# A change to a kernel

A Trainium2 kernel in Tile for eight cores. Each change is traced through the code before it is run; then its result is given, and at the end why.

## The inputs

From the reference program:

~~~python
D_MODEL = 1024
BATCH = 1
SEQ = 512
DEPTH = 2
GRID_W = 64
ROPE_THETA = 10000.0
Q_BLOCK = 128
EPS = 1e-6
N_MIXERS = 2
N_MEM = 256
MEM_HEADS = 4
MEM_HEAD_DIM = 128
MEM_W = MEM_HEADS * MEM_HEAD_DIM
MLA_HEADS = 8
MLA_Q_RANK = 384
MLA_KV_RANK = 256
MLA_NOPE = 128
MLA_ROPE = 64
MLA_V = 128
MLA_IN_W = MLA_Q_RANK + MLA_KV_RANK + MLA_ROPE
GQA_HEADS = 8
GQA_KV_HEADS = 2
GQA_HEAD_DIM = 128
GQA_Q_W = GQA_HEADS * GQA_HEAD_DIM
GQA_KV_W = GQA_KV_HEADS * GQA_HEAD_DIM
GQA_IN_W = GQA_Q_W + 2 * GQA_KV_W
MIX_W = MLA_HEADS * MLA_V + MEM_W
D_FF = -(-8 * D_MODEL // (3 * 256)) * 256
kernel_name = "hybrid_mla_gqa_memory_encoder"
_drawn_inputs = setup_float32
def setup_float32(seed: int = 0) -> dict:
    key = jax.random.key(0)
    ks = iter(jax.random.split(key, 32))
    n_mla = (DEPTH + 1) // 2
    n_gqa = DEPTH // 2
    def w(shape, fan_in):
        return jax.random.normal(next(ks), shape, jnp.float32) * (fan_in ** -0.5)
    def gain(shape):
        return 1.0 + 0.05 * jax.random.normal(next(ks), shape, jnp.float32)
    return {
        "x": jax.random.normal(next(ks), (BATCH, SEQ, D_MODEL), jnp.float32),
        "mem": jax.random.normal(next(ks), (BATCH, N_MEM, D_MODEL), jnp.float32),
        "mem_norm": gain((D_MODEL,)),
        "norm_mix": gain((DEPTH, D_MODEL)),
        "norm_ffn": gain((DEPTH, D_MODEL)),
        "w_out": w((DEPTH, MIX_W, D_MODEL), MIX_W),
        "w_mem_kv": w((DEPTH, D_MODEL, 2 * MEM_W), D_MODEL),
        "memq_norm": gain((DEPTH, MEM_HEAD_DIM)),
        "memk_norm": gain((DEPTH, MEM_HEAD_DIM)),
        "w_gate_up": w((DEPTH, D_MODEL, 2 * D_FF), D_MODEL),
        "w_down": w((DEPTH, D_FF, D_MODEL), D_FF),
        "mla_w_in": w((n_mla, D_MODEL, MLA_IN_W + MEM_W), D_MODEL),
        "mla_q_a_norm": gain((n_mla, MLA_Q_RANK)),
        "mla_w_q_b": w((n_mla, MLA_Q_RANK, MLA_HEADS * (MLA_NOPE + MLA_ROPE)), MLA_Q_RANK),
        "mla_kv_a_norm": gain((n_mla, MLA_KV_RANK)),
        "mla_w_kv_b": w((n_mla, MLA_KV_RANK, MLA_HEADS * (MLA_NOPE + MLA_V)), MLA_KV_RANK),
        "mla_q_norm": gain((n_mla, MLA_NOPE + MLA_ROPE)),
        "mla_k_norm": gain((n_mla, MLA_NOPE + MLA_ROPE)),
        "gqa_w_in": w((n_gqa, D_MODEL, GQA_IN_W + MEM_W), D_MODEL),
        "gqa_q_norm": gain((n_gqa, GQA_HEAD_DIM)),
        "gqa_k_norm": gain((n_gqa, GQA_HEAD_DIM)),
    }
def setup_float32(seed=0):
    import zlib
    import numpy as np
    out = dict(_drawn_inputs(seed))
    spreads = {}
    factors = {'mem_norm': 8.0,
     'norm_mix': 5.588,
     'memq_norm': 8.0,
     'memk_norm': 8.0,
     'mla_q_a_norm': 8.0,
     'mla_kv_a_norm': 8.0,
     'mla_q_norm': 8.0,
     'mla_k_norm': 8.0,
     'gqa_q_norm': 8.0,
     'gqa_k_norm': 8.0}
    for name, (base, spread) in spreads.items():
        noise = np.random.default_rng([zlib.crc32(name.encode()), seed]).standard_normal(out[name].shape)
        drawn = base * np.exp(spread * noise) if base else spread * noise
        out[name] = __import__('jax').numpy.asarray(drawn.astype(out[name].dtype))
    for name, factor in factors.items():
        out[name] = (out[name] * factor).astype(out[name].dtype)
    return out
def setup_inputs():
    return {k: jnp.asarray(v).astype(jnp.bfloat16) for k, v in setup_float32(0).items()}
~~~

## The kernel

This version passes the check below. Parts that the changes do not touch are left out, as marked.

~~~python
import numpy as np
import concourse.bass as bass
from concourse import mybir
from concourse.masks import make_identity
ALL = ("core_a", "core_b", "hbm")
F32 = mybir.dt.float32
F32R = mybir.dt.float32r
F16 = mybir.dt.float16
BF = mybir.dt.bfloat16
I32 = mybir.dt.int32
A = mybir.AluOpType
ACT = mybir.ActivationFunctionType
# ... lines 13 to 23 left out
for _tag, _names in {
    "A": "allcq allp0 allp1", "B": "mhl allsa", "Bh": "mg32 allh0 allh1", "C": "kq part0 part1 allsb", "E": "wm0 tab1",
    "F": "memt wm1", "G": "allkv acts0 payk acts1", "H": "sqk sqk1", "I": "sqq allkv1", "J": "xg0 qpt sqq1",
    "K": "allmq allr0 allr1", "N": "xT0 x2_0 x2_1", "O": "x1_0 x1_1", "sqx": "sqx0 sqx1 sq1", "xh": "xh0 xh1 xg1",
    "cat": "cat0 cat1", "rf": "rf0 rf1", "r2": "rd0 rd1", "vf": "vf0 vf1", "ao": "ao0 ao1", "xo": "xo tg fina",
    "xhl": "xhl finb", "tc_": "sqc t1_1", "tm": "tm_a paymq payq1", "tq": "tq t1_0", "allk": "allk allq1", "vt": "vt0 vt1",
    "q1": "t2_0 t2_1", "cg32": "cg32 k1", "x3b": "sqkm x3b",
# ... lines 31 to 33 left out
def _rope_tables(dim):
    pos = np.arange(512)
    row, col = (pos // 64).astype(np.float32), (pos % 64).astype(np.float32)
    ad = dim // 2
    inv = np.float32(10000.0) ** (-np.arange(0, ad, 2, dtype=np.float32) / np.float32(ad))
    ar, ac = row[:, None] * inv, col[:, None] * inv
    c = np.concatenate([np.cos(ar), np.cos(ar), np.cos(ac), np.cos(ac)], 1)
    s = np.concatenate([-np.sin(ar), np.sin(ar), -np.sin(ac), np.sin(ac)], 1)
    return c.T.astype(np.float32), s.T.astype(np.float32)
def _partner(d, w):
    return d ^ w
def kernel(tc, ins, outs):
    nc = tc.nc
    V, S, P, T = nc.vector, nc.scalar, nc.gpsimd, nc.tensor
    pid = nc.sync.partition_id()
    cm, sm = _rope_tables(64)
    cg, sg = _rope_tables(128)
    d_mla = nc.inline_tensor(np.concatenate([cm, sm], 0), name="rope_mla")
# ... lines 52 to 56 left out
    d_perm = nc.inline_tensor(perm, name="perms")
    d_mask = nc.inline_tensor(
        np.repeat(np.stack([np.arange(8) < 4, np.arange(8) >= 4], 1).astype(np.float32)[:, None], 128, 1), name="halves")
    with tc.sbuf_pool(name="w", bufs=1) as wp, tc.sbuf_pool(name="a", bufs=1) as ap, \
         tc.sbuf_pool(name="r", bufs=2) as rp, tc.psum_pool(name="ps", bufs=8) as pp:
        def psum(dt=F32):
            n = 512 if dt == F32 else 1024
            return pp.tile([128, n], dt, name="ps", tag="ps")
        def sb(shape, dt, name):
            return ap.tile(shape, dt, name=name, tag=SHARE.get(name, name))
        def bc(ap2, n):
            return ap2.unsqueeze(2).to_broadcast([ap2.shape[0], ap2.shape[1], n])
        def mid(ap2, n):
            return ap2.unsqueeze(1).to_broadcast([ap2.shape[0], n, ap2.shape[1]])
# ... lines 71 to 126 stand in the diff
        V.tensor_copy(out=idb[:], in_=id32[:])
        idh = sb([128, 128], F16, "idh")
        V.tensor_copy(out=idh[:], in_=id32[:])
        onesb = sb([128, 128], BF, "onesb")
        V.memset(onesb[:], 1.0)
        onesr = sb([128, 128], F32R, "onesr")
        V.tensor_copy(out=onesr[:], in_=onesb[:])
        Mdup = sb([128, 128], F32, "Mdup")
# ... lines 135 to 141 stand in the diff
            shp = list(v.shape)
            ti = rp.tile(shp, I32, name="rs_i")
            V.tensor_scalar(out=ti[:], in0=v.bitcast(I32), scalar1=1, scalar2=None, op0=A.logical_shift_right)
            V.tensor_scalar(out=out.bitcast(I32), in0=ti[:], scalar1=-1, scalar2=0x5F3759DF, op0=A.mult, op1=A.add)
            t = rp.tile(shp, F32, name="rs_t")
            for _ in range(2):
                V.tensor_mul(out=t[:], in0=out, in1=out)
                V.scalar_tensor_tensor(out=t[:], in0=t[:], scalar=-0.5, in1=v, op0=A.mult, op1=A.mult)
                V.scalar_tensor_tensor(out=out, in0=t[:], scalar=1.5, in1=out, op0=A.add, op1=A.mult)
        def collective(n, *dsts):
            return tc.collective(replica_groups=GROUPS, shared_outs=list(dsts), sems=n)
        def send(cc, i, dst, src_, pattern, kind="repeat"):
            inc = cc.remote_dma_broadcast_einops(dst, src_, remote_sem=cc.sems[i], **{kind: pattern})
# ... lines 155 to 162 stand in the diff
        def mem_in(mt):
# ... lines 164 to 189 stand in the diff
            for mt in range(2):
                T.matmul(misc[:, 256 + mt * 2:258 + mt * 2], lhsT=sqkm[:, mt * 128:mt * 128 + 128], rhs=onesr[:, 0:2], start=True, stop=True)
            vs = sb([128, 4], F32, f"vs{l}")
            V.tensor_scalar(out=vs[:, 0:2], in0=msm[:], scalar1=EPS, scalar2=None, op0=A.mult)
            V.scalar_tensor_tensor(out=vs[:, 0:2], in0=misc[:, 256:260].rearrange("p (b two) -> p b two", two=2)[:, :, 0], scalar=1.0 / 128,
                                   in1=vs[:, 0:2], op0=A.mult, op1=A.add)
            V.tensor_copy(out=vs[:, 2:4], in_=msm[:])
# ... lines 197 to 199 left out
        def mem_k_scale(l, ps, misc, rs, kdt):
            rkm = spread(rs[:, 0:2], 2, misc)
            rks = rp.tile([128, 256], F32, name="rks", bufs=1)
            S.copy(out=rks[:], in_=rkm)
# ... lines 204 to 206 left out
        def mem_vs(l, ps, rs):
            vm = sb([128, 2, 128], F16, f"vm{l}")
            for mt in range(2):
                S.mul(out=vm[:, mt], in_=ps[:, 256 + mt * 128:384 + mt * 128], mul=rs[:, 2 + mt:3 + mt])
            return vm
        def spread(cols, n, ps=None):
            hl = rp.tile([128, 2, n], BF, name=f"sprd{n}")
            V.tensor_copy(out=hl[:, 0], in_=cols)
            V.tensor_sub(out=hl[:, 1], in0=cols, in1=hl[:, 0])
            ps = psum() if ps is None else ps
            for t in range(n):
                for i in range(2):
                    T.matmul(ps[:, t * 128:(t + 1) * 128], lhsT=hl[:, i, t:t + 1].to_broadcast([128, 128]), rhs=idb[:],
                             start=(i == 0), stop=(i == 1))
            return ps[:, 0:n * 128]
        def mem_s(m):
            m["s"] = psum()
            for b in range(2):
                T.matmul(m["s"][:, b * 256:(b + 1) * 256], lhsT=m["q"][:, b * 128:(b + 1) * 128], rhs=m["k"][:], start=True, stop=True)
        def mem_head(m):
# ... lines 227 to 231 left out
            pe = m["pe"] = rp.tile([128, 512], F16, name="pe")
# ... lines 233 to 235 left out
        def mem_prob(m):
# ... lines 237 to 239 left out
            pr = m["p"] = rp.tile([128, 512], F16, name="pr")
            for b in range(2):
                V.tensor_scalar(out=pr[:, b * 256:(b + 1) * 256], in0=pe[:, b * 256:(b + 1) * 256], scalar1=rc[:, b:b + 1], scalar2=None, op0=A.mult)
        def mem_values(m, ao):
            pr, vm = m["p"], m["v"]
            tp = psum(F16)
            for j in range(4):
                T.transpose(tp[:, j * 128:(j + 1) * 128], pr[:, j * 128:(j + 1) * 128], idh[:])
            pt = rp.tile([128, 4, 128], F16, name="pt")
            V.tensor_copy(out=pt[:].rearrange("p a b -> p (a b)"), in_=tp[:, 0:512])
            po = psum()
            for b in range(2):
                for mt in range(2):
# ... lines 253 to 299 stand in the diff
        cc = cc_.__enter__()
        if True:
            pkv = psum()
# ... lines 303 to 335 stand in the diff
            for k in range(8):
                T.matmul(st[:, 132:134], lhsT=sqx0[:, k].rearrange("p a t -> p (a t)"), rhs=onesb[:, 0:2], start=(k == 0), stop=(k == 7))
            T.matmul(st[:, 64:128], lhsT=onesr[:], rhs=sqp[:], start=True, stop=True)
            for j in range(5):
                c = 128 if j < 2 else 130
                T.matmul(st[:, c:c + 2], lhsT=sqc[:, j].rearrange("p a t -> p (a t)"), rhs=onesr[:, 0:2],
                         start=(j in (0, 2)), stop=(j in (1, 4)))
            T.matmul(pk[:, 64:128], lhsT=Mdup[:], rhs=kt[:], start=True, stop=True)
# ... lines 344 to 350 left out
            V.tensor_scalar(out=v65[:, 65:66], in0=st[:, 130:131], scalar1=1.0 / 384, scalar2=e2[:], op0=A.mult, op1=A.add)
            r65 = sb([128, 66], F32, "r65")
            rsqrt(r65[:], v65[:])
            V.tensor_scalar(out=pay2[:, 64:66], in0=v65[:, 65:66].to_broadcast([128, 2]), scalar1=EPS, scalar2=None, op0=A.mult)
            V.tensor_scalar(out=pay2[:, 66:67], in0=v65[:, 64:65], scalar1=EPS, scalar2=None, op0=A.mult)
            V.tensor_copy(out=pay2[:, 67:68], in_=r65[:, 64:65])
# ... lines 357 to 365 stand in the diff
            wo = wp.tile([128, 12, 1024], BF, name=f"wout{l}", tag="W1")
            so = ins["w_out"][l].rearrange("(k p) n -> p k n", p=128)
            gate(wo[0:1, 0:12:4, 0], src_[:, 0:3])
            for k in (8, 0, 4):
                dma(out=wo[:, k:k + 4, :], in_=so[:, k:k + 4, :])
            return wo
        def load_gu(l, src_):
            wg = wp.tile([128, 8, 2, 352], BF, name=f"wgu{l}")
            sg_ = ins["w_gate_up"][l].rearrange("(k p) n -> p k n", p=128)
            gate(wg[0:1, 0, 0:2, 0], src_[:, 0:2])
            for h in range(2):
                dma(out=wg[:, :, h, :], in_=sg_[:, :, bass.ds(pid * 352 + h * 2816, 352)])
            return wg
        def load_dn(l, src_):
            wd = wp.tile([128, 3, 1024], BF, name=f"wdn{l}")
            gate(wd[0:1, 0:3:2, 0], src_[:, 0:2])
            dma(out=wd[:, 0:2, :], in_=ins["w_down"][l, 0:256].rearrange("(k p) n -> p k n", p=128))
            dma(out=wd[0:96, 2, :], in_=ins["w_down"][l, 256:352])
# ... lines 384 to 397 stand in the diff
                for i, s_ in enumerate(srcs):
                    o = (t * n + i) * 2
                    T.matmul(ps[:, o:o + 2], lhsT=s_[:, t * 128:(t + 1) * 128], rhs=onesr[:, 0:2], start=True, stop=True)
            return ps[:, 0:8 * n].rearrange("p (t i two) -> p t i two", t=4, i=n)[:, :, :, 0]
        def scales(r, n, name, d):
            sc = sb([128, 2, n], F32, name)
            for i, sgn in enumerate((1.0, -1.0)):
                V.tensor_scalar(out=sc[:, i], in0=r, scalar1=sgn * d ** -0.5, scalar2=None, op0=A.mult)
            return sc
        def mem_q_send0():
            pm = psum()
            for b in range(4):
                proj0(pm, b, 768 + b * 128)
            paymq = sb([128, 8, 64], F32, "paymq")
            for i in range(2):
                S.mul(out=paymq[:, i * 4:i * 4 + 4], in_=pm[:, 0:256].rearrange("p (h t) -> p h t", h=4), mul=hm[:, i:i + 1])
            send(cc, 3, allmq[:], paymq[:], "R p S t -> S p R t", "rearrange")
            cc_.__exit__(None, None, None)
        mem0 = {}
        pkn, pvv, pqn, pqp = psum(), psum(), psum(), psum()
        wide(pkn, wkv, 2, 0, allkv)
        sqk = sb([128, 512], F32R, "sqk")
# ... lines 420 to 428 stand in the diff
        wide(pqp, wq, 3, 128, allcq)
        S.activation(out=sqq[:, 1], in_=pqp[:], func=ACT.Square)
        qpt = sb([128, 512], F32, "qpt")
        V.tensor_mul(out=qpt[:], in0=pqp[:], in1=tq[:])
        kq = sb([128, 4, 512], F32R, "kq")
        kT, qT, qpT, kpT = (kq[:, i, :] for i in range(4))
        S.copy(out=qT, in_=pqn[:])
        est = sb([128, 4, 6], F32, "est")
# ... lines 437 to 453 stand in the diff
        V.tensor_mul(out=rr[:, 4:8], in0=rr[:, 4:8], in1=vst[:, :, 0])
        rkp = spread(rr[:, 0:4], 4)
        rhp = spread(rr[:, 4:8], 4)
# ... lines 457 to 468 stand in the diff
        V.tensor_add(out=mem0["q"][:].rearrange("p (r t) -> p r t", r=4), in0=allmq[:, 0:4], in1=allmq[:, 4:8])
        sqm0 = sb([128, 256], F32R, "sqm")
        S.activation(out=sqm0[:], in_=mem0["q"][:], func=ACT.Square)
        def mem_q_scale(m, l, misc, sq, e_ap):
            for b in range(2):
                T.matmul(misc[:, 320 + b * 2:322 + b * 2], lhsT=sq[:, b * 128:(b + 1) * 128], rhs=onesr[:, 0:2], start=True, stop=True)
            v = sb([128, 2], F32, "vmq")
            V.tensor_scalar(out=v[:], in0=e_ap[:, 0:2], scalar1=hm[:, 0:1], scalar2=None, op0=A.mult)
            V.scalar_tensor_tensor(out=v[:], in0=e_ap[:, 2:4], scalar=hm[:, 1:2], in1=v[:], op0=A.mult, op1=A.add)
            V.scalar_tensor_tensor(out=v[:], in0=misc[:, 320:324].rearrange("p (b two) -> p b two", two=2)[:, :, 0], scalar=1.0 / 128,
                                   in1=v[:], op0=A.mult, op1=A.add)
            r = sb([128, 2], F32, "rmq")
            rsqrt(r[:], v[:])
# ... lines 482 to 488 stand in the diff
            pss, prs, pts = [], [], []
            po = None
            def hook(*key):
                for f in fill.get(key, ()):
                    f(ao)
            for t in range(4):
                ps = psum()
# ... lines 496 to 498 left out
            def head(t):
# ... lines 500 to 504 left out
                pe = rp.tile([128, 512], F16, name="pe")
                S.activation(out=pe[:], in_=pss[t][:], func=ACT.Exp, bias=nb[:], scale=sc[:, 0, t:t + 1], accum_out=sm_[:])
                prs.append((pe, sm_))
            def norm(t):
# ... lines 509 to 511 left out
                pr = rp.tile([128, 512], F16, name="pr")
                V.tensor_scalar(out=pr[:], in0=pe[:], scalar1=rc[:], scalar2=None, op0=A.mult)
                tp = psum(F16)
                for j in range(4):
                    T.transpose(tp[:, j * 128:(j + 1) * 128], pr[:, j * 128:(j + 1) * 128], idh[:])
                pt = rp.tile([128, 4, 128], F16, name="pt")
                eng = S.copy if t % 2 else V.tensor_copy
                eng(out=pt[:].rearrange("p a b -> p (a b)"), in_=tp[:, 0:512])
                pts.append(pt)
            def value(t):
                for j in range(4):
                    T.matmul(po[:, t * 128:(t + 1) * 128], lhsT=vt[:, j, :], rhs=pts[t][:, j, :], start=(j == 0), stop=(j == 3))
            for i in range(6):
# ... lines 525 to 530 left out
                if i >= 2:
                    if po is None:
                        po = psum()
                    value(i - 2)
            S.copy(out=ao[:, 0:4, 0], in_=po[:, 0:256].rearrange("p (s t) -> p s t", s=4))
            V.tensor_copy(out=ao[:, 4:8, 0], in_=po[:, 256:512].rearrange("p (s t) -> p s t", s=4))
            return ao
        def scores0(t, ps):
            T.matmul(ps[:], lhsT=qpT[:, t * 128:(t + 1) * 128], rhs=kpT, start=True, stop=False)
            T.matmul(ps[:], lhsT=qT[:, t * 128:(t + 1) * 128], rhs=kT, start=False, stop=True)
        def post(l, ao, xT, wo, wgu, wdn, finish, after_r, after_p):
            g = ("ffn", l)
# ... lines 543 to 546 left out
            allr = sb([128, 8, 64], F32, f"allr{l}")
            r = sb([128, 64], F32, f"rf{l}")
            rd = sb([128, 64], F32, f"rd{l}")
            cat = sb([128, 2, 8, 64], F16, f"cat{l}")
            catm = sb([128, 4, 64], F16, "catm")
            with collective(4, cat[:], allh[:], allr[:]) as cc:
                send(cc, 0, cat[:], ao[:], "R p S c t -> S p c R t", "rearrange")
                V.tensor_add(out=catm[:], in0=cat[:, 1, 0:4], in1=cat[:, 1, 4:8])
                po = [psum(), psum()]
                sp = psum()
                for c in range(2):
                    sl = slice(c * 4, c * 4 + 4)
                    for f in range(4):
                        for k in range(12):
                            T.matmul(po[c][:, f * 64:(f + 1) * 64], lhsT=wo[:, k, (c * 4 + f) * 128:(c * 4 + f + 1) * 128],
                                     rhs=cat[:, 0, k] if k < 8 else catm[:, k - 8], start=(k == 0), stop=(k == 11))
                    V.tensor_add(out=x1[:, sl], in0=xT[:, sl], in1=po[c][:, 0:256].rearrange("p (k t) -> p k t", k=4))
                    V.tensor_mul(out=xh[:, sl], in0=x1[:, sl], in1=bc(gc(g, 8)[:, sl], 64))
                    send(cc, 1 + c, allh[:, c].rearrange("p r k t -> p r (k t)"), xh[:, sl].rearrange("p k t -> p (k t)"), "R p f -> S p R f")
                    S.activation(out=sqx[:, sl], in_=x1[:, sl], func=ACT.Square)
                for k in range(8):
                    T.matmul(sp[:, 0:64], lhsT=onesb[:], rhs=sqx[:, k, :], start=(k == 0), stop=(k == 7))
                v = sb([128, 64], F32, f"vf{l}")
# ... lines 570 to 576 stand in the diff
            for fs in ((0, 1), (2,)):
                pgu = {(f, h): psum() for f in fs for h in range(2)}
                for c in range(2):
                    for f in fs:
                        m = 128 if f < 2 else 96
                        for h in range(2):
                            for k in range(4):
                                T.matmul(pgu[f, h][0:m, :], lhsT=wgu[:, c * 4 + k, h, f * 128:f * 128 + m], rhs=allh[:, c, :, k, :],
# ... lines 585 to 596 left out
            with collective(2, allp[:]) as cc:
                for f in range(8):
                    ps = psum()
                    for kk in range(3):
                        m = 128 if kk < 2 else 96
                        T.matmul(ps[:], lhsT=wdn[0:m, kk, f * 128:(f + 1) * 128], rhs=acts[0:m, kk, :], start=(kk == 0), stop=(kk == 2))
                    if f % 2 == 0:
                        S.copy(out=part[:, f, :], in_=ps[:])
                    else:
                        V.tensor_copy(out=part[:, f, :], in_=ps[:])
                    if f % 4 == 3:
                        c = f // 4
                        send(cc, c, allp[:, c], part[:, c * 4:c * 4 + 4].rearrange("p f (s t) -> p f s t", s=8), "R p f S t -> S p R f t", "rearrange")
                after_p(allp[0:1, 0, 0, 0, :])
                for c in range(2):
                    ps = psum()
                    for r_ in range(8):
                        T.matmul(ps[:, 0:256], lhsT=idb[:], rhs=allp[:, c, r_].rearrange("p f t -> p (f t)"), start=(r_ == 0), stop=(r_ == 7))
                    sl = slice(c * 4, c * 4 + 4)
                    tmp = rp.tile([128, 4, 64], F32, name="tmp", bufs=1)
                    V.tensor_mul(out=tmp[:], in0=ps[:, 0:256].rearrange("p (k t) -> p k t", k=4), in1=mid(rd[:], 4))
                    finish(c, sl, x1, tmp, x2)
# ... lines 619 to 623 left out
        mem1 = {}
        xg1 = sb([128, 8, 64], F16, "xg1")
        sq1 = sb([128, 8, 2, 64], BF, "sq1")
        hold = {}
        def finish0(c, sl, x1, tmp, x2):
            V.tensor_add(out=x2[:, sl], in0=x1[:, sl], in1=tmp[:])
            V.tensor_mul(out=xg1[:, sl], in0=x2[:, sl], in1=bc(gc(("mix", 1), 8)[:, sl], 64))
            for i in range(2):
                S.activation(out=sq1[:, sl, i], in_=x2[:, sl], func=ACT.Square)
            if c == 0:
                hold["w"] = [psum(), psum(), psum()]
                hold["s"] = psum()
            for blk in (8, 9, 10, 11, 0, 1, 2, 3, 4, 5, 6, 7, 12, 13, 14, 15):
                ps, o = (hold["w"][0], blk) if blk < 8 else (hold["w"][1], blk - 8) if blk < 12 else (hold["w"][2], blk - 12)
                for k in range(c * 4, c * 4 + 4):
                    T.matmul(ps[:, o * 64:(o + 1) * 64], lhsT=win1[:, k, blk * 128:(blk + 1) * 128], rhs=xg1[:, k, :],
                             start=(o == 0 and k == 0), stop=(k == 7 and o == (7 if blk < 8 else 3)))
        win1 = wp.tile([128, 8, 2048], BF, name="win1", tag="W2")
        s1 = ins["gqa_w_in"][0].rearrange("(k p) n -> p k n", p=128)
        def load_late(allr):
            gate(win1[0:1, 0:8:2, 0], allr[:, 0:4])
            for k in range(0, 8, 2):
                dma(out=win1[:, k:k + 2, :], in_=s1[:, k:k + 2, :])
            gate(tg[0:1, 0, 0:1], allr[:, 0:1].bitcast(F16))
            dma(out=tg[:], in_=d_gqa[:, :].rearrange("p (a n) -> p a n", a=2))
            for i, (j, col) in enumerate(((0, gc("gq", 1)), (1, gsw[:, 2:3]), (0, gc("gk", 1)), (1, gsw[:, 3:4]))):
                S.mul(out=tab1[:, i], in_=tg[:, j], mul=col)
        tab1 = sb([128, 4, 512], F16, "tab1")
        def load_wm1(a_):
            wm[1] = sb([128, 8, 2, 128], BF, "wm1")
            gate(wm[1][0:1, 0, 0:2, 0], a_[:, 0:2])
            load_wm(1)
        x2 = post(0, ao0, xT, wo0, gu0, dn0, finish0, load_late, load_wm1)
        payk = sb([128, 8, 2, 64], F16, "payk")
        payq1 = sb([128, 8, 2, 64], F16, "payq1")
        pays1 = sb([128, 2], F32, "pays1")
        allkv1 = sb([128, 2, 8, 64], F16, "allkv1")
        allq1 = sb([128, 2, 8, 64], F16, "allq1")
        alls1 = sb([128, 8, 2], F32, "alls1")
        mem1["ps"] = psum()
        misc1 = psum()
        with collective(3, allkv1[:], allq1[:], alls1[:]) as cc:
# ... lines 666 to 668 left out
            for a_ in range(2):
                S.copy(out=p4[:, a_, :, 1, :], in_=kv4[:, 2 + a_:3 + a_, :].to_broadcast([128, 4, 64]))
            send(cc, 0, allkv1[:], payk[:], "R p S c t -> S p c R t", "rearrange")
            V.tensor_copy(out=payq1[:, :, 0], in_=hold["w"][0][:].rearrange("p (b t) -> p b t", b=8))
            for i in range(2):
                S.mul(out=payq1[:, i * 4:i * 4 + 4, 1], in_=hold["w"][2][:, 0:256].rearrange("p (b t) -> p b t", b=4), mul=hm[:, i:i + 1])
            send(cc, 1, allq1[:], payq1[:], "R p S c t -> S p c R t", "rearrange")
            for k in range(8):
                T.matmul(hold["s"][:, 0:2], lhsT=sq1[:, k].rearrange("p a t -> p (a t)"), rhs=onesb[:, 0:2], start=(k == 0), stop=(k == 7))
            v1 = sb([128, 1], F32, "v1")
            V.tensor_scalar(out=v1[:], in0=hold["s"][:, 0:1], scalar1=1.0 / 1024, scalar2=EPS, op0=A.mult, op1=A.add)
# ... lines 680 to 688 stand in the diff
        gu1 = load_gu(1, allq1[0:1, 0, 0, :].bitcast(BF))
        dn1 = load_dn(1, allq1[0:1, 0, 0, :].bitcast(BF))
        kraw, vraw = (allkv1[:, i].rearrange("p r t -> p (r t)") for i in range(2))
        qraw = allq1[:, 0].rearrange("p r t -> p (r t)")
        sqk1 = sb([128, 512], F32R, "sqk1")
        sqq1 = sb([128, 512], F32R, "sqq1")
        S.activation(out=sqk1[:], in_=kraw, func=ACT.Square)
        S.activation(out=sqq1[:], in_=qraw, func=ACT.Square)
        roped = []
        for i, raw in enumerate((kraw, qraw)):
            ps = psum()
            T.matmul(ps[:], lhsT=perms[:, 0, :], rhs=raw, start=True, stop=True)
            t1 = sb([128, 512], F16, f"t1_{i}")
            V.tensor_mul(out=t1[:], in0=raw, in1=tab1[:, 2 - 2 * i])
            t2 = sb([128, 512], F16, f"t2_{i}")
# ... lines 704 to 710 left out
        V.scalar_tensor_tensor(out=vst1[:], in0=stats(psum(), [sqk1[:], sqq1[:]]), scalar=1.0 / 128,
# ... lines 712 to 714 left out
        mem1["q"] = sb([128, 256], F16, "qm1")
        V.tensor_add(out=mem1["q"][:].rearrange("p (r t) -> p r t", r=4), in0=allq1[:, 1, 0:4], in1=allq1[:, 1, 4:8])
        sqm1 = sb([128, 256], F32R, "sqm")
        S.activation(out=sqm1[:], in_=mem1["q"][:], func=ACT.Square)
        rk1 = spread(r31[:, :, 0], 4)
        sc1 = scales(r31[:, :, 1], 4, "sc1", 128)
        k1 = sb([128, 512], F16, "k1")
        V.tensor_mul(out=k1[:], in0=roped[0][:], in1=rk1)
        vt1 = sb([128, 4, 128], F16, "vt1")
        def values1():
            vps = psum(F16)
            for t in range(4):
                T.transpose(vps[:, t * 128:(t + 1) * 128], vraw[:, t * 128:(t + 1) * 128], idh[:])
            for t in range(4):
                S.mul(out=vt1[:, t, :], in_=vps[:, t * 128:(t + 1) * 128], mul=est1[:, t, 1:2])
        def scores1(t, ps):
            T.matmul(ps[:], lhsT=roped[1][:, t * 128:(t + 1) * 128], rhs=k1[:], start=True, stop=True)
        ao1 = attention(1, scores1, vt1, sc1, plan(mem1, lambda: mem_q_scale(mem1, 1, misc1, sqm1, est1[:, :, 0]), values1))
        x3b = sb([128, 8, 64], BF, "x3b")
        ccf = {}
        def finish1(c, sl, x1, tmp, x2):
            V.tensor_add(out=x3b[:, sl], in0=x1[:, sl], in1=tmp[:])
        post(1, ao1, x2, wo1, gu1, dn1, finish1, lambda a_: None, lambda a_: None)
        alls = [sb([64, 8, 512], BF, f"alls{c}") for c in "ab"]
        with collective(2, alls[0][:], alls[1][:]) as cc:
            for c in range(2):
                fin = sb([64, 512], BF, f"fin{'ab'[c]}")
                ps = psum(BF)
                for k in range(4):
                    T.transpose(ps[0:64, k * 128:(k + 1) * 128], x3b[:, c * 4 + k, :], idb[:])
                V.tensor_copy(out=fin[:], in_=ps[0:64, 0:512])
                send(cc, c, alls[c][:], fin[:], "R p f -> S p R f")
                dma(out=outs[0][0, :, c * 512:(c + 1) * 512].rearrange("(r t) n -> t r n", t=64), in_=alls[c][:])
~~~

## The check

Each version is built for the chip and then run in the instruction-level simulator with its race detector on. The run must end, and the outputs must be finite and agree with the reference within bounds. A version can fail by a data race, a semaphore race, a deadlock, NaN or inf, wrong values, a read of memory that it has not written, or a refusal by the build. The simulator fills memory that was never written with NaN and refuses most reads of bytes that still belong to an earlier tile. Tile gives a tile its slot at its first write; tiles of one tag take their slots in the order in which the code first writes them, while other ready work may be reordered; a deadlock over slots is found when the kernel is built. The race detector takes semaphore waits and drains, with what follows from them, as order. Queue order serves between TensorE's matmuls and transposes, except in the row-tile case below; on another engine it does not order a compute instruction's write after an earlier compute instruction's read, whatever the distance. It also counts as data races, when nothing orders them, two engines on one PSUM bank and 32-partition quadrant, reads included; two matmuls from different row tiles of one tiling mode into one bank and quadrant; and two Pool instructions in which different Q7 cores both read or both write the same 16 partitions, the cores being counted from each operand's start partition. A wait on an engine's compute instruction covers its earlier compute instructions. Most reads of SBUF or PSUM bytes last written under another tensor's name are refused, padding included.

## Change 1, to the kernel above

~~~diff
--- before.py
+++ after.py
@@ -71,56 +71,52 @@
         dma = nc.sync.dma_start
         xo = sb([128, 1024], BF, "xo")
         dma(out=xo[0:64, :], in_=ins["x"][0])
+        G0 = sb([16, 128], BF, "G0")
+        S.dma_start(out=G0[:], in_=ins["norm_mix"].rearrange("l (k p) -> (l k) p", p=128))
         G1 = sb([64, 128], BF, "G1")
-        G2 = sb([64, 128], BF, "G2")
         V.memset(G1[:], 0.0)
-        V.memset(G2[:], 0.0)
-        gcol, fill = {}, [0, 0]
-        def grow(g, names, ap_, n, w=128):
-            o = fill[g]
-            (S.dma_start, dma)[g](out=(G1, G2)[g][o:o + n, 0:w], in_=ap_)
-            fill[g] += n
-            for i, (name, c) in enumerate(names):
-                gcol[name] = 64 * g + o + c
-        grow(0, [(("mix", 0), 0), (("mix", 1), 8)], ins["norm_mix"].rearrange("l (k p) -> (l k) p", p=128), 16)
-        grow(0, [("kva", 0)], ins["mla_kv_a_norm"][0].rearrange("(k p) -> k p", p=128), 2)
-        grow(0, [("qa", 0)], ins["mla_q_a_norm"][0].rearrange("(k p) -> k p", p=128), 3)
-        grow(0, [("qpe", 0)], ins["mla_q_norm"][:, 128:192], 1, 64)
-        grow(0, [("kpe", 0)], ins["mla_k_norm"][:, 128:192], 1, 64)
-        grow(0, [("gq", 0)], ins["gqa_q_norm"][:, :], 1)
-        grow(0, [("gk", 0)], ins["gqa_k_norm"][:, :], 1)
+        gcol, fill = {("mix", 0): 64, ("mix", 1): 72}, [0]
+        def grow(eng, names, ap_, n, w=128):
+            o = fill[0]
+            eng(out=G1[o:o + n, 0:w], in_=ap_)
+            fill[0] += n
+            for name, c in names:
+                gcol[name] = o + c
         win0 = wp.tile([128, 8, 1280], BF, name="win0", tag="W2")
         src = ins["mla_w_in"][0].rearrange("(k p) n -> p k n", p=128)
-        dma(out=win0[:, :, 0:256], in_=src[:, :, 384:640])
-        dma(out=win0[:, :, 256:640], in_=src[:, :, 0:384])
-        dma(out=win0[:, :, 640:704], in_=src[:, :, 640:704])
+        dma(out=win0[:, :, 0:320], in_=src[:, :, 384:704])
+        grow(S.dma_start, [("kva", 0)], ins["mla_kv_a_norm"][0].rearrange("(k p) -> k p", p=128), 2)
+        grow(S.dma_start, [("qa", 0)], ins["mla_q_a_norm"][0].rearrange("(k p) -> k p", p=128), 3)
+        grow(S.dma_start, [("qpe", 0)], ins["mla_q_norm"][:, 128:192], 1, 64)
+        grow(S.dma_start, [("kpe", 0)], ins["mla_k_norm"][:, 128:192], 1, 64)
+        grow(S.dma_start, [("gq", 0)], ins["gqa_q_norm"][:, :], 1)
+        grow(S.dma_start, [("gk", 0)], ins["gqa_k_norm"][:, :], 1)
+        dma(out=win0[:, :, 384:768], in_=src[:, :, 0:384])
+        perms = sb([128, 2, 128], F16, "perms")
+        dma(out=perms[:], in_=d_perm[:, :].rearrange("p (a n) -> p a n", a=2))
+        grow(dma, [("mem", 0)], ins["mem_norm"].rearrange("(k p) -> k p", p=128), 8)
+        grow(dma, [(("ffn", 0), 0), (("ffn", 1), 8)], ins["norm_ffn"].rearrange("l (k p) -> (l k) p", p=128), 16)
+        grow(dma, [("memq", 0)], ins["memq_norm"][:, :], 2)
+        grow(dma, [("memk", 0)], ins["memk_norm"][:, :], 2)
+        grow(dma, [("qn", 0)], ins["mla_q_norm"][:, 0:128], 1)
+        grow(dma, [("kn", 0)], ins["mla_k_norm"][:, 0:128], 1)
         tm_o = sb([128, 64], F32, "tm_o")
         dma(out=tm_o[:], in_=d_mla[:, bass.ds(pid * 64, 64)])
-        perms = sb([128, 2, 128], F16, "perms")
-        dma(out=perms[:], in_=d_perm[:, :].rearrange("p (a n) -> p a n", a=2))
         wkv = wp.tile([128, 2, 256], BF, name="wkv")
         dma(out=wkv[:], in_=ins["mla_w_kv_b"][0].rearrange("(k p) n -> p k n", p=128))
         wq = wp.tile([128, 3, 256], BF, name="wq")
         dma(out=wq[:, :, 0:192], in_=ins["mla_w_q_b"][0].rearrange("(k p) n -> p k n", p=128))
+        tm_a = sb([128, 512], F32, "tm_a")
+        dma(out=tm_a[:], in_=d_mla[:, :])
+        hm = sb([128, 2], F32, "hm")
+        dma(out=hm[:], in_=d_mask[bass.ds(pid, 1), :, :].rearrange("a p o -> (a p) o"))
         memt = sb([128, 2, 1024], BF, "memt")
-        dma(out=memt[:], in_=ins["mem"][0].rearrange("(t p) n -> p t n", p=128))
         wm = [sb([128, 8, 2, 128], BF, "wm0"), None]
         mcol = (pid % 4) * 128
         def load_wm(l):
             for i in range(2):
                 dma(out=wm[l][:, :, i, :],
                     in_=ins["w_mem_kv"][l].rearrange("(k p) n -> p k n", p=128)[:, :, bass.ds(mcol + i * 512, 128)])
-        load_wm(0)
-        grow(1, [("mem", 0)], ins["mem_norm"].rearrange("(k p) -> k p", p=128), 8)
-        grow(1, [(("ffn", 0), 0), (("ffn", 1), 8)], ins["norm_ffn"].rearrange("l (k p) -> (l k) p", p=128), 16)
-        grow(1, [("memq", 0)], ins["memq_norm"][:, :], 2)
-        grow(1, [("memk", 0)], ins["memk_norm"][:, :], 2)
-        grow(1, [("qn", 0)], ins["mla_q_norm"][:, 0:128], 1)
-        grow(1, [("kn", 0)], ins["mla_k_norm"][:, 0:128], 1)
-        hm = sb([128, 2], F32, "hm")
-        dma(out=hm[:], in_=d_mask[bass.ds(pid, 1), :, :].rearrange("a p o -> (a p) o"))
-        tm_a = sb([128, 512], F32, "tm_a")
-        dma(out=tm_a[:], in_=d_mla[:, :])
         id32 = sb([128, 128], F32, "id32")
         make_identity(nc, id32[:])
         idb = sb([128, 128], BF, "idb")
@@ -135,7 +131,7 @@
         for a in range(2):
             for b in range(2):
                 V.tensor_copy(out=Mdup[a * 64:a * 64 + 64, b * 64:b * 64 + 64], in_=id32[a * 64:a * 64 + 64, a * 64:a * 64 + 64])
-        gains = sb([128, 128], F32, "gains")
+        gains = sb([128, 80], F32, "gains")
         def gc(name, n):
             return gains[:, gcol[name]:gcol[name] + n]
         def rsqrt(out, v):
@@ -155,8 +151,7 @@
             cc.wait_inc(cc.sems[i], inc, acquire=[dst])
         def gate(dst, src_):
             dma(out=dst, in_=src_)
-        mhl = sb([128, 2, 8, 256], F16, "mhl")
-        mg32 = sb([128, 2, 8, 128], F32, "mg32")
+        mhl = sb([128, 8, 256], F16, "mhl")
         junk = sb([128, 1024], BF, "junk")
         msm = sb([128, 2], F32, "msm")
         ssm = sb([128, 2], F32, "ssm")
@@ -164,26 +159,19 @@
             mps = psum(BF)
             for k in range(8):
                 T.transpose(mps[:, k * 128:(k + 1) * 128], memt[:, mt, k * 128:(k + 1) * 128], idb[:])
-            V.tensor_mul(out=mg32[:, mt], in0=mps[:].rearrange("p (k t) -> p k t", k=8), in1=bc(gc("mem", 8), 128))
-            S.copy(out=mhl[:, 0, :, mt * 128:mt * 128 + 128], in_=mg32[:, mt])
-        def mem_lo():
-            for mt in range(2):
-                sl = slice(mt * 128, mt * 128 + 128)
-                V.tensor_sub(out=mhl[:, 1, :, sl], in0=mg32[:, mt], in1=mhl[:, 0, :, sl])
+            V.tensor_mul(out=mhl[:, :, mt * 128:mt * 128 + 128], in0=mps[:].rearrange("p (k t) -> p k t", k=8), in1=bc(gc("mem", 8), 128))
         def mem_ms():
             for mt in range(2):
                 S.activation(out=junk[:], in_=memt[:, mt, :], func=ACT.Square, accum_out=ssm[:, mt:mt + 1])
             V.tensor_scalar(out=msm[:], in0=ssm[:], scalar1=1.0 / 1024, scalar2=EPS, op0=A.mult, op1=A.add)
-        def mem_k(l, ps, nhl, hls):
-            for hl in hls:
+        def mem_k(l, ps):
+            for k in range(8):
+                T.matmul(ps[:, 0:256], lhsT=wm[l][:, k, 0, :], rhs=mhl[:, k, :], start=(k == 0), stop=(k == 7))
+        def mem_v(l, ps):
+            for mt in range(2):
                 for k in range(8):
-                    T.matmul(ps[:, 0:256], lhsT=wm[l][:, k, 0, :], rhs=mhl[:, hl, k, :], start=(k == 0 and hl == 0), stop=(k == 7 and hl == nhl - 1))
-        def mem_v(l, ps, nhl):
-            for mt in range(2):
-                for hl in range(nhl):
-                    for k in range(8):
-                        T.matmul(ps[:, 256 + mt * 128:384 + mt * 128], lhsT=mhl[:, hl, k, mt * 128:mt * 128 + 128], rhs=wm[l][:, k, 1, :],
-                                 start=(k == 0 and hl == 0), stop=(k == 7 and hl == nhl - 1))
+                    T.matmul(ps[:, 256 + mt * 128:384 + mt * 128], lhsT=mhl[:, k, mt * 128:mt * 128 + 128], rhs=wm[l][:, k, 1, :],
+                             start=(k == 0), stop=(k == 7))
         def mem_k_stats(l, ps, misc):
             sqkm = sb([128, 256], F32R, "sqkm")
             S.activation(out=sqkm[:], in_=ps[:, 0:256], func=ACT.Square)
@@ -253,47 +241,32 @@
                     T.matmul(po[:, b * 128:(b + 1) * 128], lhsT=vm[:, mt, :], rhs=pt[:, b * 2 + mt, :], start=(mt == 0), stop=(mt == 1))
             for i in range(2):
                 S.mul(out=ao[:, i * 4:i * 4 + 4, 1, :], in_=po[:, 0:256].rearrange("p (s t) -> p s t", s=4), mul=hm[:, i:i + 1])
-        g1 = psum(BF)
-        T.transpose(g1[:, 0:64], G1[:], idb[0:64, 0:64])
+        g0 = psum(BF)
+        T.transpose(g0[:, 0:16], G0[:], idb[0:16, 0:16])
         xps = psum(BF)
         for k in range(8):
             T.transpose(xps[:, k * 64:(k + 1) * 64], xo[0:64, k * 128:(k + 1) * 128], idb[0:64, 0:64])
-        V.tensor_copy(out=gains[:, 0:64], in_=g1[:, 0:64])
+        V.tensor_copy(out=gains[:, 64:80], in_=g0[:, 0:16])
         xps3 = xps[:, 0:512].rearrange("p (k t) -> p k t", k=8)
-        xg = sb([128, 8, 64], F32, "xg0")
+        xg = sb([128, 8, 64], F16, "xg0")
         V.tensor_mul(out=xg[:], in0=xps3, in1=bc(gc(("mix", 0), 8), 64))
-        xhl = sb([128, 2, 8, 64], BF, "xhl")
-        V.tensor_copy(out=xhl[:, 0], in_=xg[:])
-        V.tensor_sub(out=xhl[:, 1], in0=xg[:], in1=xhl[:, 0])
         sqx0 = sb([128, 8, 2, 64], BF, "sqx0")
         for i in range(2):
             S.activation(out=sqx0[:, :, i], in_=xps3, func=ACT.Square)
         xT = sb([128, 8, 64], F32, "xT0")
         S.copy(out=xT[:], in_=xps3)
         for i in range(2):
-            S.copy(out=win0[:, :, 704:768].rearrange("p k (b i w) -> p k b i w", b=2, i=2)[:, :, :, i],
-                          in_=win0[:, :, 640:704].rearrange("p k (b i w) -> p k b i w", b=2, i=2)[:, :, :, 1 - i])
-            S.copy(out=wq[:, :, 192:256].rearrange("p k (b i w) -> p k b i w", b=2, i=2)[:, :, :, i],
-                          in_=wq[:, :, 128:192].rearrange("p k (b i w) -> p k b i w", b=2, i=2)[:, :, :, 1 - i])
-        gsw_i = sb([128, 4], BF, "gsw_i")
-        V.tensor_copy(out=gsw_i[:], in_=gc("qpe", 4))
-        gps = psum()
-        T.matmul(gps[:, 0:2], lhsT=perms[:, 1, :], rhs=gsw_i[:, 0:2], start=True, stop=True)
-        T.matmul(gps[:, 2:4], lhsT=perms[:, 0, :], rhs=gsw_i[:, 2:4], start=True, stop=True)
-        gsw = sb([128, 4], F32, "gsw")
-        V.tensor_copy(out=gsw[:], in_=gps[:, 0:4])
+            S.copy(out=win0[:, :, 320:384].rearrange("p k (b i w) -> p k b i w", b=2, i=2)[:, :, :, i],
+                          in_=win0[:, :, 256:320].rearrange("p k (b i w) -> p k b i w", b=2, i=2)[:, :, :, 1 - i])
         def proj0(ps, blk, col):
             for k in range(8):
-                for hl in range(2):
-                    T.matmul(ps[:, blk * 64:(blk + 1) * 64], lhsT=win0[:, k, col:col + 128], rhs=xhl[:, hl, k, :],
-                             start=(k == 0 and hl == 0), stop=(k == 7 and hl == 1))
+                T.matmul(ps[:, blk * 64:(blk + 1) * 64], lhsT=win0[:, k, col:col + 128], rhs=xg[:, k, :], start=(k == 0), stop=(k == 7))
         sqc = sb([128, 5, 2, 64], F32R, "sqc")
-        cg32 = sb([128, 5, 64], F32, "cg32")
-        paykv = sb([128, 2, 2, 64], BF, "paykv")
-        payq = sb([128, 2, 3, 64], BF, "payq")
+        paykv = sb([128, 2, 64], F16, "paykv")
+        payq = sb([128, 3, 64], F16, "payq")
         pay2 = sb([128, 70], F32, "pay2")
-        allkv = sb([128, 2, 2, 8, 64], BF, "allkv")
-        allcq = sb([128, 2, 3, 8, 64], BF, "allcq")
+        allkv = sb([128, 2, 8, 64], F16, "allkv")
+        allcq = sb([128, 3, 8, 64], F16, "allcq")
         allk = sb([128, 8, 70], F32, "allk")
         allmq = sb([128, 8, 64], F32, "allmq")
         cc_ = collective(4, allkv[:], allcq[:], allk[:], allmq[:])
@@ -303,33 +276,34 @@
             for b in range(2):
                 proj0(pkv, b, b * 128)
             pkv3 = pkv[:, 0:128].rearrange("p (b t) -> p b t", b=2)
-            V.tensor_mul(out=cg32[:, 0:2], in0=pkv3, in1=bc(gc("kva", 2), 64))
-            V.tensor_copy(out=paykv[:, 0], in_=cg32[:, 0:2])
-            V.tensor_sub(out=paykv[:, 1], in0=cg32[:, 0:2], in1=paykv[:, 0])
-            send(cc, 0, allkv[:].rearrange("p h j r t -> p (h j) r t"), paykv[:].rearrange("p h j t -> p (h j) t"), "R p j t -> S p j R t")
+            g1 = psum(BF)
+            T.transpose(g1[:, 0:64], G1[:], idb[0:64, 0:64])
+            V.tensor_copy(out=gains[:, 0:64], in_=g1[:, 0:64])
+            V.tensor_mul(out=paykv[:], in0=pkv3, in1=bc(gc("kva", 2), 64))
+            send(cc, 0, allkv[:], paykv[:], "R p j t -> S p j R t")
             for i in range(2):
                 S.activation(out=sqc[:, 0:2, i], in_=pkv3, func=ACT.Square)
-            mem_ms()
-            pq = psum()
-            for b in range(3):
-                proj0(pq, b, 256 + b * 128)
-            pq3 = pq[:, 0:192].rearrange("p (b t) -> p b t", b=3)
-            V.tensor_mul(out=cg32[:, 2:5], in0=pq3, in1=bc(gc("qa", 3), 64))
-            V.tensor_copy(out=payq[:, 0], in_=cg32[:, 2:5])
-            V.tensor_sub(out=payq[:, 1], in0=cg32[:, 2:5], in1=payq[:, 0])
-            send(cc, 1, allcq[:].rearrange("p h j r t -> p (h j) r t"), payq[:].rearrange("p h j t -> p (h j) t"), "R p j t -> S p j R t")
-            for i in range(2):
-                S.activation(out=sqc[:, 2:5, i], in_=pq3, func=ACT.Square)
+            gsw_i = sb([128, 4], BF, "gsw_i")
+            V.tensor_copy(out=gsw_i[:], in_=gc("qpe", 4))
+            gps = psum()
+            T.matmul(gps[:, 0:2], lhsT=perms[:, 1, :], rhs=gsw_i[:, 0:2], start=True, stop=True)
+            T.matmul(gps[:, 2:4], lhsT=perms[:, 0, :], rhs=gsw_i[:, 2:4], start=True, stop=True)
+            gsw = sb([128, 4], F32, "gsw")
+            V.tensor_copy(out=gsw[:], in_=gps[:, 0:4])
             pk = psum()
-            proj0(pk, 0, 640)
-            g2 = psum(BF)
-            T.transpose(g2[:, 0:64], G2[:], idb[0:64, 0:64])
-            V.tensor_copy(out=gains[:, 64:128], in_=g2[:, 0:64])
-            mem_in(0)
+            proj0(pk, 0, 256)
             kt = sb([128, 64], F32, "kt")
             V.scalar_tensor_tensor(out=kt[:], in0=pk[:, 0:64], scalar=gsw[:, 1:2], in1=tm_o[:], op0=A.mult, op1=A.mult)
             sqp = sb([128, 64], F32R, "sqp")
             S.activation(out=sqp[:], in_=pk[:, 0:64], func=ACT.Square)
+            pq = psum()
+            for b in range(3):
+                proj0(pq, b, 384 + b * 128)
+            pq3 = pq[:, 0:192].rearrange("p (b t) -> p b t", b=3)
+            V.tensor_mul(out=payq[:], in0=pq3, in1=bc(gc("qa", 3), 64))
+            send(cc, 1, allcq[:], payq[:], "R p j t -> S p j R t")
+            for i in range(2):
+                S.activation(out=sqc[:, 2:5, i], in_=pq3, func=ACT.Square)
             st = psum()
             for k in range(8):
                 T.matmul(st[:, 0:64], lhsT=onesb[:], rhs=sqx0[:, k, 0], start=(k == 0), stop=(k == 7))
@@ -357,9 +331,11 @@
             V.tensor_copy(out=pay2[:, 68:70], in_=e2[:].to_broadcast([128, 2]))
             V.tensor_mul(out=pay2[:, 0:64], in0=pk[:, 64:128], in1=r65[:, 0:64])
             send(cc, 2, allk[:], pay2[:], "R p f -> S p R f")
-            mem_in(1)
-            mem_lo()
-        gate(win0[0:1, 0, 768:769], payq[0:1, 1, 0, 0:1])
+        gate(memt[0:1, 0:2, 0], paykv[0:1, 0, 0:2].bitcast(BF))
+        dma(out=memt[:], in_=ins["mem"][0].rearrange("(t p) n -> p t n", p=128))
+        gate(wm[0][0:1, 0, 0:2, 0], pay2[0:1, 0:2].bitcast(BF)[:, 1::2])
+        load_wm(0)
+        gate(win0[0:1, 0, 768:769], pay2[0:1, 0:1].bitcast(BF)[:, 1:2])
         dma(out=win0[:, :, 768:1280], in_=src[:, :, 704:1216])
         tg = sb([128, 2, 512], F16, "tg")
         def load_wout(l, src_):
@@ -384,14 +360,16 @@
             return wd
         gnope = sb([128, 1], F32, "gnope")
         V.tensor_mul(out=gnope[:], in0=gc("qn", 1), in1=gc("kn", 1))
+        for i in range(2):
+            S.copy(out=wq[:, :, 192:256].rearrange("p k (b i w) -> p k b i w", b=2, i=2)[:, :, :, i],
+                   in_=wq[:, :, 128:192].rearrange("p k (b i w) -> p k b i w", b=2, i=2)[:, :, :, 1 - i])
         gmem = sb([128, 2], F32, "gmem")
         V.tensor_mul(out=gmem[:], in0=gc("memq", 2), in1=gc("memk", 2))
         tq = sb([128, 512], F32, "tq")
         S.mul(out=tq[:], in_=tm_a[:], mul=gsw[:, 0:1])
         def wide(ps, w, nj, c, src_):
             for j in range(nj):
-                for hl in range(2):
-                    T.matmul(ps[:], lhsT=w[:, j, c:c + 128], rhs=src_[:, hl, j], start=(j == 0 and hl == 0), stop=(j == nj - 1 and hl == 1))
+                T.matmul(ps[:], lhsT=w[:, j, c:c + 128], rhs=src_[:, j], start=(j == 0), stop=(j == nj - 1))
         def stats(ps, srcs):
             n = len(srcs)
             for t in range(4):
@@ -420,9 +398,8 @@
         S.activation(out=sqk[:], in_=pkn[:], func=ACT.Square)
         for t in range(4):
             for j in range(2):
-                for hl in range(2):
-                    T.matmul(pvv[:, t * 128:(t + 1) * 128], lhsT=allkv[:, hl, j, 2 * t:2 * t + 2].rearrange("p r t -> p (r t)"),
-                             rhs=wkv[:, j, 128:256], start=(j == 0 and hl == 0), stop=(j == 1 and hl == 1))
+                T.matmul(pvv[:, t * 128:(t + 1) * 128], lhsT=allkv[:, j, 2 * t:2 * t + 2].rearrange("p r t -> p (r t)"),
+                         rhs=wkv[:, j, 128:256], start=(j == 0), stop=(j == 1))
         wide(pqn, wq, 3, 0, allcq)
         sqq = sb([128, 2, 512], F32R, "sqq")
         S.activation(out=sqq[:, 0], in_=pqn[:], func=ACT.Square)
@@ -437,17 +414,16 @@
         for h in range(2):
             V.tensor_copy(out=est[h * 64:h * 64 + 64], in_=allk[h * 64:h * 64 + 64, h::2, 64:70])
         P.tensor_copy(out=kpT.rearrange("p (r t) -> p r t", r=8), in_=allk[:, :, 0:64])
-        pmk0 = psum()
-        mem_k(0, pmk0, 2, (0,))
+        mem_ms()
         sps = stats(psum(), [sqq[:, 0], sqq[:, 1], sqk[:]])
         vst = sb([128, 4, 3], F32, "vst")
         V.scalar_tensor_tensor(out=vst[:], in0=sps, scalar=1.0 / 128, in1=est[:, :, 0:3], op0=A.mult, op1=A.add)
         r3 = sb([128, 4, 3], F32, "r3")
         rsqrt(r3[:].rearrange("p a b -> p (a b)"), vst[:].rearrange("p a b -> p (a b)"))
         mem_q_send0()
-        wo0 = load_wout(0, allmq[0:1, 0, :].bitcast(BF))
-        gu0 = load_gu(0, allmq[0:1, 0, :].bitcast(BF))
-        dn0 = load_dn(0, allmq[0:1, 0, :].bitcast(BF))
+        wo0 = load_wout(0, allmq[0:1, 0, :].bitcast(BF)[:, 1::2])
+        gu0 = load_gu(0, allmq[0:1, 0, :].bitcast(BF)[:, 1::2])
+        dn0 = load_dn(0, allmq[0:1, 0, :].bitcast(BF)[:, 1::2])
         rr = sb([128, 8], F32, "rr")
         V.tensor_copy(out=rr[:, 0:4], in_=r3[:, :, 2])
         V.tensor_mul(out=rr[:, 4:8], in0=r3[:, :, 0], in1=r3[:, :, 1])
@@ -457,12 +433,15 @@
         scq = scales(r3[:, :, 0], 4, "scq", 192)
         rk = rp.tile([128, 512], F32, name="gn")
         S.copy(out=rk[:], in_=rkp)
-        mem_k(0, pmk0, 2, (1,))
         V.scalar_tensor_tensor(out=kT, in0=pkn[:], scalar=gnope[:], in1=rk[:], op0=A.mult, op1=A.mult)
         V.tensor_mul(out=qpT, in0=qpt[:], in1=rhp)
         vt0 = sb([128, 4, 128], F16, "vt0")
         for t in range(4):
             S.mul(out=vt0[:, t, :], in_=pvv[:, t * 128:(t + 1) * 128], mul=est[:, t, 3:4])
+        for mt in range(2):
+            mem_in(mt)
+        pmk0 = psum()
+        mem_k(0, pmk0)
         misc0 = psum()
         mem0["r"] = mem_k_stats(0, pmk0, misc0)
         mem0["q"] = sb([128, 256], F32R, "qm0")
@@ -482,7 +461,7 @@
             m["sc"] = scales(r[:], 2, f"scm{l}", 128)
         def mem_rest0():
             mem0["k"] = mem_k_scale(0, pmk0, misc0, mem0["r"], F32R)
-            mem_v(0, pmk0, 2)
+            mem_v(0, pmk0)
             mem0["v"] = mem_vs(0, pmk0, mem0["r"])
         def attention(l, scores, vt, sc, fill):
             ao = sb([128, 8, 2, 64], F16, f"ao{l}")
@@ -570,7 +549,7 @@
                 V.tensor_scalar(out=v[:], in0=sp[:, 0:64], scalar1=1.0 / 1024, scalar2=EPS, op0=A.mult, op1=A.add)
                 rsqrt(r[:], v[:])
                 send(cc, 3, allr[:], r[:], "R p f -> S p R f")
-            after_r(allr[0:1, 0, :].bitcast(BF))
+            after_r(allr[0:1, 0, :].bitcast(BF)[:, 1::2])
             V.tensor_scalar(out=rd[:], in0=r[:], scalar1=0.5, scalar2=None, op0=A.mult)
             allr_ = allr[:].rearrange("p r t -> p (r t)")
             acts = sb([128, 3, 512], BF, f"acts{l}")
@@ -680,9 +659,9 @@
             V.tensor_scalar(out=pays1[:, 0:1], in0=v1[:], scalar1=EPS, scalar2=None, op0=A.mult)
             rsqrt(pays1[:, 1:2], v1[:])
             send(cc, 2, alls1[:], pays1[:], "R p f -> S p R f")
-        mem_k(1, mem1["ps"], 1, (0,))
+        mem_k(1, mem1["ps"])
         rs1 = mem_k_stats(1, mem1["ps"], misc1)
-        mem_v(1, mem1["ps"], 1)
+        mem_v(1, mem1["ps"])
         mem1["k"] = mem_k_scale(1, mem1["ps"], misc1, rs1, F16)
         mem1["v"] = mem_vs(1, mem1["ps"], rs1)
         wo1 = load_wout(1, allq1[0:1, 0, 0, :].bitcast(BF))
~~~

### Trace

1. The hunks in order.
 - Hunk 1: G0 `[16, 128]` is new, G2 goes, `gcol` is rebuilt, `win0` columns are reordered, loads are reordered, and the `memt` and `wm0` loads are removed here.
 - Hunk 2: `gains` shrinks to 80 columns.
 - Hunks 3 and 4: `mhl` loses its hi/lo axis, `mg32` and `mem_lo` go, and `mem_k`/`mem_v` make one pass.
 - Hunk 5: `g0` transpose, F16 `xg`, no `xhl`, no `cg32`; `paykv`, `payq`, `allkv`, `allcq` become single F16.
 - Hunk 6: `g1` and `gsw` move into the collective, and `pk` comes before `pq`.
 - Hunk 7: `memt`, `wm0` and the rest of `win0` are loaded behind gates.
 - Hunks 8 and 9: the `wq` swap moves; `wide` and `pvv` make one pass.
 - Hunks 10 to 12: `mem_ms`, `mem_in`, `pmk0` move later; gates use `[:, 1::2]`; `mem_rest0` adapts.
 - Hunks 13 and 14: the `after_r` argument; layer 1 calls.

2. Gain rows. `fill[0]` runs: kva 0-1, qa 2-4, qpe 5, kpe 6, gq 7, gk 8, mem 9-16, ffn 17-32, memq 33-34, memk 35-36, qn 37, kn 38. All fit the 64 rows of G1, which is zeroed first, so the 64-wide rows have zero tails. `gc("qpe", 4)` is columns 5-8, which are qpe, kpe, gq, gk as `gsw` expects. mix 0 is 64-71 and mix 1 is 72-79, written by `gains[:, 64:80]` from `g0[:, 0:16]`. `xg` reads after that copy. `kva`, `qa` and `gsw_i` read after the copy of `g1` into columns 0-63, and `mem`, `qn`, `memq` later still. Every column has a writer.

3. `win0` columns. `src[:, :, 384:704]` fills 0:320: kv in 0:256, the rope key in 256:320. The two S copies write 320:384 from the swapped halves. Query is 384:768, memory query 768:1280. `proj0` uses 0, 128 for kv, 256 for `pk` (to 384), 384, 512, 640 for `pq`, and 768 + b*128 up to 1280. `wq[:, :, 192:256]` is now written after the collective body but ahead of `wide(pqp, wq, 3, 128, allcq)`. Closed.

4. Operand legality. `proj0` now multiplies BF `win0` by F16 `xg`. `finish0` is existing code of the same form: `lhsT=win1` in BF with `rhs=xg1` in F16. `wide` has BF weights against F16 `allkv`; `pvv` reverses the roles as `mem_v` does with `mhl` and `wm`. V writes F16 to SBUF from one PSUM input plus an SBUF gain, so the one-PSUM-input limit in the Trainium skill's PSUM page holds. The G0 transpose has 16 rows against `idb[0:16, 0:16]`, and its 16 outputs are contiguous and even in number, so each pair fills one word. All row tiles start at partition 0.

5. F16 range: can it overflow? `xg` is about 5.6 times unit x, so tens at most. `paykv` is near 5.6 * 8 = 45 rms, a few hundred at the tail. `mhl` is 8 times unit mem. All are far under 65504.

6. Sends. `allkv` is `[128, 2, 8, 64]` and `paykv` `[128, 2, 64]`; `"R p j t -> S p j R t"` gives p, j=2, R=8, t=64. `allcq` has j=3. The semaphore indices 0, 1, 2 and later 3 are unchanged, each with one send and one wait. The readers `src_[:, j]` and `allkv[:, j, 2*t:2*t+2]` match the new rank. No semaphore gains a second increment.

7. Gates. `pay2[0:1, 0:2].bitcast(BF)[:, 1::2]` takes elements 1 and 3, two values for `wm[0][0:1, 0, 0:2, 0]`. `allmq[0:1, 0, :]` gives 128 halves, 64 after the step, and at most three are used. The odd halves are the upper halves of finite fp32 values, so the BF values are finite. `paykv` bits seen as BF are a NaN only from 0x7F80 up, which finite F16 never reaches. In `load_late`, `allr[:, 0:1].bitcast(F16)` is one element between equal sizes; no printed line rules it out. The real loads overwrite each gated byte, as both DMAs touch the same bytes and Tile orders them.

8. Late loads. `memt` is read by `mem_ms` and `mem_in`, both after its DMA in code. `wm0` is read by `mem_k(0, pmk0)` and `mem_v`. Its tag E partner `tab1` is first written in `load_late`, after attention 0. Tag F's `wm1` is written in `after_p`, after the last `memt` read. `mhl` is read until layer 1 and its tag partner `allsa` comes at the end. `tm_a` is read by `tq` before `paymq` takes tag tm.

9. Tag J is "xg0 qpt sqq1" with one buffer. Before, `xg0` died after `xhl` was formed. Now `proj0` reads `xg`, and `mem_q_send0` calls `proj0(pm, b, 768 + b * 128)` after `V.tensor_mul(out=qpt[:], ...)` in code order. So `qpt` cannot get its slot until the `pm` matmuls finish. Does that form a cycle?
 - The `pm` matmuls need `win0` columns 768 and up, whose gate needs `pay2`; `xg0` itself; and a PSUM slot.
 - None reads `qpt`. The PSUM tile written just ahead is the stats tile, which needs `sqq` and `sqk`, made from `pqn`, `pqp`, `pkn`, not from `qpt`.

10. Slots for step 9. The eight early tiles g0, xps, pkv, g1, gps, pk, pq, st have all their readers inside the printed first collective or its left-out lines 344-350, ahead of `pkn`. Then pkn, pvv, pqn, pqp, stats, pm are six of eight. `pqp` stays held until `qpt` is written, yet `pm` still has a slot. `rkp` and `rhp` make eight, and stats and `pm` free on their own reads. So `pm` runs, `xg0` is released, `qpt` is written, and `qpT` follows. DVE work such as `vst` and `r3` is not a successor of `qpt` and may go ahead, since other ready work can be reordered. `sqq1` comes after `qpT` has read `qpt`. This inversion costs time but closes no cycle.

11. Later PSUM: two `mem_in` tiles, then `pmk0` and `misc0`. By then `pkn`, `pvv`, `pqn`, `pqp`, `rkp`, `rhp` all have their last readers earlier in code. Attention 0 keeps `pmk0` and `misc0` open until the fill functions, as it did before. Each `mps` is read once and freed. No slot loop appears.

12. Removed order. `mem_lo`, G2 and the hi/lo subtractions take no semaphore away; Tile creates those waits. The Pool copy into `kpT` is unchanged. Space shrinks: `mhl` alone by 4 KiB, `mg32` gone, G0 costing 256 bytes.

13. Accuracy. Hi/lo pairs (about 16 bits in BF, more in F16) become one F16 rounding, about 2e-4 relative rms. With gains 8 on q and k, logits have a spread near 64. One rounding shifts a logit by about 0.013, and `xg`, kv and q together by about 0.03. Layer 1 already takes F16 `xg1`, `payk` and `k1` at the same gains and F16 `mhl` once. `acts` in BF adds about 1e-3 to the residual stream of layer 0, a larger source than the new one through most entries. The error grows moderately and the bound is not printed, so this remains the main doubt.

14. Weighing. No race, unwritten read or illegal operand was found. The riskiest new access is the late read of `xg0` under tag J; it closes because `mem_q_send0`'s matmuls depend on nothing that follows `qpt`. The remaining risks are wrong values from single F16, then a slot refusal at build. The forecast is a pass.

Verdict before the run: it passes the check (chance of passing: 70 in 100).

### Result

The version passed the check.

## Why change 1 passed

A near version produced NaN or inf:

~~~text
concourse.bass_interp.WorkerFailure: Worker process crashed during simulation: 3 (exit code 1)
Worker 3 raised bass_rust.NonfiniteError: allmq_194 has 1 nan elements, 33.33333333333333%
~~~

From that version to this one:

~~~diff
--- before.py
+++ after.py
@@ -334,7 +334,7 @@
         gate(memt[0:1, 0:2, 0], paykv[0:1, 0, 0:2].bitcast(BF))
         dma(out=memt[:], in_=ins["mem"][0].rearrange("(t p) n -> p t n", p=128))
-        gate(wm[0][0:1, 0, 0:2, 0], pay2[0:1, 0:1].bitcast(BF))
+        gate(wm[0][0:1, 0, 0:2, 0], pay2[0:1, 0:2].bitcast(BF)[:, 1::2])
         load_wm(0)
-        gate(win0[0:1, 0, 768:769], pay2[0:1, 0:1].bitcast(BF)[:, 0:1])
+        gate(win0[0:1, 0, 768:769], pay2[0:1, 0:1].bitcast(BF)[:, 1:2])
         dma(out=win0[:, :, 768:1280], in_=src[:, :, 704:1216])
         tg = sb([128, 2, 512], F16, "tg")
@@ -422,7 +422,7 @@
         rsqrt(r3[:].rearrange("p a b -> p (a b)"), vst[:].rearrange("p a b -> p (a b)"))
         mem_q_send0()
-        wo0 = load_wout(0, allmq[0:1, 0, :].bitcast(BF))
-        gu0 = load_gu(0, allmq[0:1, 0, :].bitcast(BF))
-        dn0 = load_dn(0, allmq[0:1, 0, :].bitcast(BF))
+        wo0 = load_wout(0, allmq[0:1, 0, :].bitcast(BF)[:, 1::2])
+        gu0 = load_gu(0, allmq[0:1, 0, :].bitcast(BF)[:, 1::2])
+        dn0 = load_dn(0, allmq[0:1, 0, :].bitcast(BF)[:, 1::2])
         rr = sb([128, 8], F32, "rr")
         V.tensor_copy(out=rr[:, 0:4], in_=r3[:, :, 2])
@@ -550,5 +550,5 @@
                 rsqrt(r[:], v[:])
                 send(cc, 3, allr[:], r[:], "R p f -> S p R f")
-            after_r(allr[0:1, 0, :].bitcast(BF))
+            after_r(allr[0:1, 0, :].bitcast(BF)[:, 1::2])
             V.tensor_scalar(out=rd[:], in0=r[:], scalar1=0.5, scalar2=None, op0=A.mult)
             allr_ = allr[:].rearrange("p r t -> p (r t)")
~~~

The version could most easily have broken at the gates: small DMAs that copy a few elements of finished fp32 data, seen as BF, only to time a weight load. The low half of a finite fp32 word is arbitrary mantissa bits and may read as a BF NaN. The high half keeps sign and exponent, so a finite word gives a finite BF value.

`wo0 = load_wout(0, allmq[0:1, 0, :].bitcast(BF)[:, 1::2])` takes high halves only. In the near version the same call lacked `[:, 1::2]`, so `gate(wo[0:1, 0:12:4, 0], src_[:, 0:3])` read low, high, low. The message fits: one NaN of three elements (33.33%) of `allmq` on worker 3. Which low half it was is not printed. The `pay2` and `allr` gates carried the same exposure; the step, or `[:, 1:2]` in the `win0` gate, covers them too.

The bit argument comes from the number formats and the code; that a non-finite operand stops the run comes from the message. The original kernel has the bare `allmq` and `allr` views and passed; no printed line protects them, so its low halves likely just held no NaN pattern.

The `paykv` gate needs no step: the sign bit aside, finite F16 bits stay below 0x7C00, under BF's 0x7F80. `xg0` stays live until the `pm` matmuls, which need nothing from `qpt`, so tag J closes no cycle.

On a chip. No chip run of this version is shown, and a pass in the simulator leaves that open.

The trace in hindsight. Step 7 decided it: "The odd halves are the upper halves of finite fp32 values" is exactly what the near version lacked. Step 12 is false in counting `mhl`'s 4 KiB as space saved: `mhl` drops from 8192 to 4096 bytes, but tag B also holds `allsa`, `[64, 8, 512]` in BF, 8192 bytes, so that slot keeps its size. Nor does `mg32` going free its slot: tag Bh also holds `allh0`, whose sends show 2 x 8 x 256 elements, 8192 bytes at two bytes each (its dtype is in left-out lines), as much as `mg32` took. Space does shrink elsewhere: tag xhl goes from the 2048 bytes of `xhl` to the 1024 of `finb`. Its "G0 costing 256 bytes" is offset by G2, also 256 bytes, going. The pass settles step 13's doubt about single F16 for this test's inputs, and steps 9 to 11 on slot order. Step 13's error sizes were estimates without a printed bound; step 10 leaned partly on left-out lines 344-350, and it misplaces the readers of `g0` and `xps`, which stand before the collective is entered, though still ahead of `pkn` as its argument needs; step 7's closing of the `tg` gate on "no printed line rules it out" was a guess. That gate reads the high half as F16, which is finite only while the fp32 magnitude is below 2^121; `allr` holds inverse square roots of values of at least `EPS`, so it is.

To carry over. When a DMA gate copies fp32 data through a BF view merely to order a load, check which half of each word it takes: with finite words only the high halves are sure to be finite.
